# Tail of the expert-output accumulation: the last two weight tiles are folded together per output part, and the final residual add and store run in five parts

A Trainium2 kernel in raw Bass, reviewed for correctness before it was run.

## The reference

~~~python
import math
import jax, jax.numpy as jnp
from jax import lax
import numpy as np
D_MODEL = 1024
BATCH = 1
SEQ = 256
DEPTH = 1
HEAD_DIM = 64
NSA_HEADS = 8
NSA_GROUPS = 2
NSA_HPG = NSA_HEADS // NSA_GROUPS
CMP_LEN = 32
CMP_STRIDE = 16
CMP_HIDDEN = 256
SEL_BLOCK = 64
SEL_TOPN = 16
WINDOW = 512
SB_HEADS = 8
Q_BLOCK = 128
ROPE_THETA = 10000.0
PEER_HEADS = 8
PEER_NKEYS = 128
PEER_N_EXPERTS = PEER_NKEYS * PEER_NKEYS
PEER_QDIM = 256
PEER_TOPK = 16
PEER_CHUNK = 128
EPS = 1e-6
NEG = -1e30
NSA_W = NSA_HEADS * HEAD_DIM
KV_W = NSA_GROUPS * HEAD_DIM
SB_W = SB_HEADS * HEAD_DIM
IN_WIDTH = NSA_W + 6 * KV_W + 3 * NSA_HEADS + 3 * SB_W + 2 * D_MODEL
kernel_name = "hybrid_nsa_stickbreaking_peer_block"
def rms_norm(x, g):
    xf = x.astype(jnp.float32)
    return xf * lax.rsqrt(jnp.mean(xf * xf, axis=-1, keepdims=True) + EPS) * g.astype(jnp.float32)
def rope(x, pos):
    half = HEAD_DIM // 2
    freqs = ROPE_THETA ** (-jnp.arange(half, dtype=jnp.float32) / half)
    ang = pos.astype(jnp.float32)[:, None] * freqs[None, :]
    cos, sin = jnp.cos(ang), jnp.sin(ang)
    x1, x2 = x[..., :half], x[..., half:]
    return jnp.concatenate([x1 * cos - x2 * sin, x2 * cos + x1 * sin], axis=-1)
def compress(tok, pos_emb, w1, w2):
    s = tok.shape[2]
    nc = (s - CMP_LEN) // CMP_STRIDE + 1
    idx = jnp.arange(nc)[:, None] * CMP_STRIDE + jnp.arange(CMP_LEN)[None, :]
    blocks = tok[:, :, idx] + pos_emb.astype(jnp.float32)
    flat = blocks.reshape(blocks.shape[0], blocks.shape[1], nc, CMP_LEN * HEAD_DIM)
    return jax.nn.gelu(flat @ w1) @ w2
def token_mixers(xn, w_in, q_norm_g, k_norm_g, cmp_pos_k, cmp_pos_v, cmp_k_w1, cmp_k_w2,
                 cmp_v_w1, cmp_v_w2, w_branch_nsa, w_branch_sb, w_out):
    b, s, _ = xn.shape
    scale = 1.0 / math.sqrt(HEAD_DIM)
    pos = jnp.arange(s)
    proj = xn @ w_in
    c0 = NSA_W
    c1 = c0 + 6 * KV_W
    c2 = c1 + 3 * NSA_HEADS
    c3 = c2 + 3 * SB_W
    q_n, kv_n, g_n, qkv_sb, br_g = jnp.split(proj, [c0, c1, c2, c3], axis=-1)
    q = q_n.reshape(b, s, NSA_GROUPS, NSA_HPG, HEAD_DIM).transpose(0, 2, 3, 1, 4)
    q = rope(rms_norm(q, q_norm_g), pos)
    kv = kv_n.reshape(b, s, 6, NSA_GROUPS, HEAD_DIM).transpose(2, 0, 3, 1, 4)
    k_c, v_c, k_s, v_s, k_w, v_w = kv[0], kv[1], kv[2], kv[3], kv[4], kv[5]
    nc = (s - CMP_LEN) // CMP_STRIDE + 1
    cmp_end = jnp.arange(nc) * CMP_STRIDE + CMP_LEN - 1
    kc = rope(rms_norm(compress(k_c, cmp_pos_k, cmp_k_w1, cmp_k_w2), k_norm_g[0]), cmp_end)
    vc = compress(v_c, cmp_pos_v, cmp_v_w1, cmp_v_w2)
    k_s = rope(rms_norm(k_s, k_norm_g[1]), pos)
    k_w = rope(rms_norm(k_w, k_norm_g[2]), pos)
    ns = s // SEL_BLOCK
    n_sel = min(SEL_TOPN, ns)
    ks_blocks = k_s.reshape(b, NSA_GROUPS, ns, SEL_BLOCK, HEAD_DIM)
    vs_blocks = v_s.reshape(b, NSA_GROUPS, ns, SEL_BLOCK, HEAD_DIM)
    pad = ((0, 0), (0, 0), (WINDOW, 0), (0, 0))
    kw_pad = jnp.pad(k_w, pad)
    vw_pad = jnp.pad(v_w, pad)
    g_nsa = jax.nn.sigmoid(g_n.reshape(b, s, 3, NSA_GROUPS, NSA_HPG).transpose(2, 0, 3, 4, 1))
    c_start = jnp.arange(nc) * CMP_STRIDE
    j_start = jnp.arange(ns) * SEL_BLOCK
    overlap = jnp.clip(jnp.minimum(c_start[:, None] + CMP_LEN, j_start[None, :] + SEL_BLOCK)
                       - jnp.maximum(c_start[:, None], j_start[None, :]), 0).astype(jnp.float32) / CMP_LEN
    bi = jnp.arange(b)[:, None, None, None]
    gi = jnp.arange(NSA_GROUPS)[None, :, None, None]
    blk = jnp.arange(ns)
    sb = qkv_sb.reshape(b, s, 3, SB_HEADS, HEAD_DIM).transpose(2, 0, 3, 1, 4)
    q_sb, k_sb, v_sb = sb[0], sb[1], sb[2]
    def block_fn(bidx):
        t0 = bidx * Q_BLOCK
        t = t0 + jnp.arange(Q_BLOCK)
        qb = lax.dynamic_slice_in_dim(q, t0, Q_BLOCK, axis=3)
        sc = jnp.einsum('bghtd,bgcd->bghtc', qb, kc) * scale
        cmask = cmp_end[None, :] <= t[:, None]
        has_c = (t >= CMP_LEN - 1).astype(jnp.float32)[:, None]
        pc = jax.nn.softmax(jnp.where(cmask, sc, NEG), axis=-1) * has_c
        o_cmp = jnp.einsum('bghtc,bgcd->bghtd', pc, vc)
        imp = jnp.einsum('bghtc,cj->bgtj', pc, overlap)
        cur = t // SEL_BLOCK
        forced = (blk[None, :] == 0) | (blk[None, :] == cur[:, None]) | (blk[None, :] == cur[:, None] - 1)
        valid = blk[None, :] * SEL_BLOCK <= t[:, None]
        score = jnp.where(forced, 1e4, jnp.where(valid, imp, -1e4))
        _, sel = lax.top_k(score, n_sel)
        ks_g = ks_blocks[bi, gi, sel]
        vs_g = vs_blocks[bi, gi, sel]
        ss = jnp.einsum('bghtd,bgtnld->bghtnl', qb, ks_g) * scale
        spos = sel[..., None] * SEL_BLOCK + jnp.arange(SEL_BLOCK)
        smask = spos <= t[None, None, :, None, None]
        ps = jax.nn.softmax(jnp.where(smask[:, :, None], ss, NEG), axis=(-2, -1))
        o_sel = jnp.einsum('bghtnl,bgtnld->bghtd', ps, vs_g)
        kwb = lax.dynamic_slice_in_dim(kw_pad, t0, WINDOW + Q_BLOCK, axis=2)
        vwb = lax.dynamic_slice_in_dim(vw_pad, t0, WINDOW + Q_BLOCK, axis=2)
        wpos = t0 - WINDOW + jnp.arange(WINDOW + Q_BLOCK)
        wmask = (wpos[None, :] >= 0) & (wpos[None, :] <= t[:, None]) & (wpos[None, :] > t[:, None] - WINDOW)
        sw = jnp.einsum('bghtd,bgkd->bghtk', qb, kwb) * scale
        pw = jax.nn.softmax(jnp.where(wmask, sw, NEG), axis=-1)
        o_win = jnp.einsum('bghtk,bgkd->bghtd', pw, vwb)
        gb = lax.dynamic_slice_in_dim(g_nsa, t0, Q_BLOCK, axis=4)[..., None]
        o_nsa = gb[0] * o_cmp + gb[1] * o_sel + gb[2] * o_win
        qsb = lax.dynamic_slice_in_dim(q_sb, t0, Q_BLOCK, axis=2)
        z = jnp.einsum('bhtd,bhsd->bhts', qsb, k_sb) * scale
        m = pos[None, :] < t[:, None]
        l1m = jnp.where(m, jax.nn.log_sigmoid(-z), 0.0)
        after = lax.cumsum(l1m, axis=3, reverse=True) - l1m
        a_w = jnp.where(m, jnp.exp(jax.nn.log_sigmoid(z) + after), 0.0)
        o_sb = jnp.einsum('bhts,bhsd->bhtd', a_w, v_sb)
        return o_nsa, o_sb
    o_nsa_all, o_sb_all = lax.map(block_fn, jnp.arange(s // Q_BLOCK))
    o_nsa = o_nsa_all.transpose(1, 0, 4, 2, 3, 5).reshape(b, s, NSA_W)
    o_sb = o_sb_all.transpose(1, 0, 3, 2, 4).reshape(b, s, SB_W)
    gate_a, gate_b = jnp.split(jax.nn.sigmoid(br_g), 2, axis=-1)
    merged = gate_a * (o_nsa @ w_branch_nsa) + gate_b * (o_sb @ w_branch_sb)
    return merged @ w_out
def peer(xn, wq, subkeys, u, v):
    d = xn.shape[-1]
    tokens = xn.reshape(-1, PEER_CHUNK, d)
    def chunk_fn(xc):
        q = (xc @ wq).reshape(PEER_CHUNK, PEER_HEADS, 2, PEER_QDIM // 2)
        sc = jnp.einsum('thpd,pkd->thpk', q, subkeys)
        sv, si = lax.top_k(sc, PEER_TOPK)
        cand = sv[:, :, 0, :, None] + sv[:, :, 1, None, :]
        cv, ci = lax.top_k(cand.reshape(PEER_CHUNK, PEER_HEADS, PEER_TOPK * PEER_TOPK), PEER_TOPK)
        i1 = jnp.take_along_axis(si[:, :, 0], ci // PEER_TOPK, axis=-1)
        i2 = jnp.take_along_axis(si[:, :, 1], ci % PEER_TOPK, axis=-1)
        e = i1 * PEER_NKEYS + i2
        g = jax.nn.softmax(cv.astype(jnp.float32), axis=-1)
        act = jax.nn.gelu(jnp.einsum('td,thkd->thk', xc, u[e]))
        return jnp.einsum('thk,thkd->td', g * act, v[e])
    return lax.map(chunk_fn, tokens).reshape(xn.shape)
def setup_inputs(seed: int = 0) -> dict:
    key = jax.random.key(seed)
    ks = jax.random.split(key, 20)
    f = jnp.float32
    nrm = lambda k, shape, sc: jax.random.normal(k, shape, f) * sc
    L = DEPTH
    return {
        "x": nrm(ks[0], (BATCH, SEQ, D_MODEL), 1.0),
        "norm1_g": 1.0 + nrm(ks[1], (L, D_MODEL), 0.02),
        "w_in": nrm(ks[2], (L, D_MODEL, IN_WIDTH), D_MODEL ** -0.5),
        "q_norm_g": 1.0 + nrm(ks[3], (L, HEAD_DIM), 0.02),
        "k_norm_g": 1.0 + nrm(ks[4], (L, 3, HEAD_DIM), 0.02),
        "cmp_pos_k": nrm(ks[5], (L, CMP_LEN, HEAD_DIM), 0.1),
        "cmp_pos_v": nrm(ks[6], (L, CMP_LEN, HEAD_DIM), 0.1),
        "cmp_k_w1": nrm(ks[7], (L, CMP_LEN * HEAD_DIM, CMP_HIDDEN), (CMP_LEN * HEAD_DIM) ** -0.5),
        "cmp_k_w2": nrm(ks[8], (L, CMP_HIDDEN, HEAD_DIM), CMP_HIDDEN ** -0.5),
        "cmp_v_w1": nrm(ks[9], (L, CMP_LEN * HEAD_DIM, CMP_HIDDEN), (CMP_LEN * HEAD_DIM) ** -0.5),
        "cmp_v_w2": nrm(ks[10], (L, CMP_HIDDEN, HEAD_DIM), CMP_HIDDEN ** -0.5),
        "w_branch_nsa": nrm(ks[11], (L, NSA_W, D_MODEL), NSA_W ** -0.5),
        "w_branch_sb": nrm(ks[12], (L, SB_W, D_MODEL), SB_W ** -0.5),
        "w_out": nrm(ks[13], (L, D_MODEL, D_MODEL), D_MODEL ** -0.5),
        "norm2_g": 1.0 + nrm(ks[14], (L, D_MODEL), 0.02),
        "peer_w_query": nrm(ks[15], (L, D_MODEL, PEER_HEADS * PEER_QDIM), D_MODEL ** -0.5),
        "peer_subkeys": nrm(ks[16], (L, 2, PEER_NKEYS, PEER_QDIM // 2), (PEER_QDIM // 2) ** -0.5),
        "peer_u": nrm(ks[17], (L, PEER_N_EXPERTS, D_MODEL), D_MODEL ** -0.5),
        "peer_v": nrm(ks[18], (L, PEER_N_EXPERTS, D_MODEL), 0.5),
    }
def reference(x, norm1_g, w_in, q_norm_g, k_norm_g, cmp_pos_k, cmp_pos_v, cmp_k_w1, cmp_k_w2,
              cmp_v_w1, cmp_v_w2, w_branch_nsa, w_branch_sb, w_out, norm2_g, peer_w_query,
              peer_subkeys, peer_u, peer_v):
    h = x.astype(jnp.float32)
    for l in range(DEPTH):
        xn = rms_norm(h, norm1_g[l])
        h = h + token_mixers(xn, w_in[l], q_norm_g[l], k_norm_g[l], cmp_pos_k[l], cmp_pos_v[l],
                             cmp_k_w1[l], cmp_k_w2[l], cmp_v_w1[l], cmp_v_w2[l],
                             w_branch_nsa[l], w_branch_sb[l], w_out[l])
        hn = rms_norm(h, norm2_g[l])
        h = h + peer(hn, peer_w_query[l], peer_subkeys[l], peer_u[l], peer_v[l])
    return h.astype(x.dtype)
_drawn_inputs = setup_inputs
def setup_inputs(seed=0):
    import zlib
    import numpy as np
    out = dict(_drawn_inputs(seed))
    spreads = {}
    factors = {'q_norm_g': 4.612, 'k_norm_g': 5.526, 'cmp_pos_k': 2.995}
    for name, (base, spread) in spreads.items():
        noise = np.random.default_rng([zlib.crc32(name.encode()), seed]).standard_normal(out[name].shape)
        drawn = base * np.exp(spread * noise) if base else spread * noise
        out[name] = __import__('jax').numpy.asarray(drawn.astype(out[name].dtype))
    for name, factor in factors.items():
        out[name] = (out[name] * factor).astype(out[name].dtype)
    return out
~~~

## The kernel before

This version passed the check below.

Parts that the change does not touch are left out, as marked.

~~~python
from contextlib import ExitStack
import numpy as np
import concourse.bass as bass
from concourse import mybir
F32 = mybir.dt.float32
F32R = mybir.dt.float32r
U32 = mybir.dt.uint32
ALU = mybir.AluOpType
ACT = mybir.ActivationFunctionType
AXX = mybir.AxisListType.X
P = 128
D = 1024
T = 256
TB = T // P
KT = D // P
HD = 64
NH = 8
NG = 2
NC_ = (T - 32) // 16 + 1
CL = 32
CH = 256
TOPK = 16
NK = 128
NBLK = 128
EPS = 1e-6
NEG = -1e30
SCALE = 0.125
T_KC, T_VC = 0, 1
T_KV, T_Q = (2, 3, 5, 7), (10, 12, 14, 16)
T_W1 = (4, 6, 8, 9, 11, 13, 15, 17)
T_QSB, T_KSB = 18, 22
T_VSB = 26
T_GATE = 30
T_BR = 46
T_WQ = 62
N_PRE = 78
N_ALL = N_PRE + 2 * NBLK
RING = 4
SPLIT = 3
UNROLL = 12
WARM = 3
ROUTER = 62
NGRP = T // 4
HALF = NBLK // 2
EARLY = 7
TILES_KEYS, TILES_PAIRS = 14, 25
TILES_NUMBERS = ROUTER - 2 - TILES_KEYS - TILES_PAIRS
PARAMS = dict(g2=8, qg=64, kgc=64, kgs=128, posk=16, posv=16, w2k=128, w2v=128, subk=256, gw=192)
CONSTS = dict(cos=128, sin=128, cosc=64, sinc=64, tri=128, ones=128, mask=384 + 2 * NC_, msb=384, hasc=1, fold=32)
KEPT = dict(ident=128, iota=128, iota16=16, g1=8)
# ... lines 51 to 56 left out
PAR, NPAR = offsets(PARAMS)
CST, NCST = offsets(CONSTS)
KEP, NKEP = offsets(KEPT)
def build(nc, x_d, wpre_d, u_d, v_d, par_d, cst_d, kep_d, out_d):
    with ExitStack() as ctx:
        def sb(name, shape, dt=F32):
            return ctx.enter_context(nc.sbuf_tensor(name, shape, dt))
        def sem(name):
            return ctx.enter_context(nc.semaphore(name))
        bank = [ctx.enter_context(nc.psum_tensor(f"bank{i}", [P, 512], F32)) for i in range(8)]
        u_bank = (bank[4], bank[5], bank[3])
        big = sb("big", [P, NBLK * T])
        raw = sb("raw", [P, RING, 1024])
        hi = sb("hi", [P, SPLIT, 1024], F32R)
        lo = sb("lo", [P, SPLIT, 1024], F32R)
        xhi = sb("xhi", [P, 8, T], F32R)
        xlo = sb("xlo", [P, 8, T], F32R)
        auxh = sb("auxh", [P, SPLIT * T], F32R)
        auxl = sb("auxl", [P, SPLIT * T], F32R)
        kep = sb("kep", [P, NKEP])
        eT = sb("eT", [P, 3, T])
        gw2 = sb("gw2", [P, T, 2], F32R)
        same = sb("same", [P, 2, 4, HALF])
        oneA = sb("oneA", [P, 2, 4, 2, HALF], F32R)
        gsum = sb("gsum", [P, HALF, 4])
        oneB = sb("oneB", [P, 2, 4, P], F32R)
        flatA, flatB = (oneA[:, :, :, :, :].rearrange("p q t r k -> p (q t r k)"),
                        oneB[:, :, :, :].rearrange("p q t k -> p (q t k)"))
        flatG = gw2[:, :, :].rearrange("p t r -> p (t r)")
        ohi = [flat[:, z * T:(z + 1) * T] for flat, n in ((flatB, 4), (auxh, 3), (flatG, 1)) for z in range(n)]
        olo = [flat[:, z * T:(z + 1) * T] for flat, n in ((flatA, 4), (auxl, 3)) for z in range(n)] + [flatG[:, T:2 * T]]
        out_parts = ((0, 4, flatB, flatA), (4, 3, auxh[:, :], auxl[:, :]), (7, 1, flatG[:, 0:T], flatG[:, T:2 * T]))
        mixh, mixl = xhi[:, 0:2, :], xlo[:, 0:2, :]
        pieces = [flat[:, z * T:(z + 1) * T] for flat, n in (
            (flatB, 4), (flatA, 4), (auxh, 3), (auxl, 3), (gw2[:, :, :].rearrange("p t r -> p (t r)"), 2)) for z in range(n)]
        xqh, xql = pieces[:KT], pieces[KT:]
        gwh, gwl = (gw2[:, :, :].rearrange("p t r -> p (t r)")[:, z * 192:(z + 1) * 192] for z in range(2))
        at = [0]
        def carve(n, start=None):
            if start is not None:
                at[0] = start
            a = at[0]
            at[0] += n
            assert at[0] <= NBLK * T
            return big[:, a:a + n]
        h = carve(TB * D).rearrange("p (b d) -> p b d", b=TB)
        par = carve(NPAR)
        cst = carve(NCST)
        def pv(k):
            a, n = PAR[k]
            return par[:, a:a + n]
        def cv_(k):
            a, n = CST[k]
            return cst[:, a:a + n]
        ident = kep[:, KEP["ident"][0]:KEP["ident"][0] + P]
        iota = kep[:, KEP["iota"][0]:KEP["iota"][0] + P]
        iota16 = kep[:, KEP["iota16"][0]:KEP["iota16"][0] + 16]
        g1 = kep[:, KEP["g1"][0]:KEP["g1"][0] + 8]
        xs = carve(TB * D).rearrange("p (b d) -> p b d", b=TB)
        st = carve(64)
        eps = carve(1)
        gcq, gsq = (carve(128).rearrange("p (b d) -> p b d", b=2) for _ in range(2))
        gck, gsk = (carve(256).rearrange("p (b s d) -> p b s d", b=2, s=2) for _ in range(2))
        gcc, gsc = carve(64), carve(64)
        nrm_at = at[0]
        nrm_n, nrm_a, nrm_b, nrm_q, nrm_c = carve(512), carve(512), carve(512), carve(512), carve(128)
        qrot = carve(1024).rearrange("p (b c) -> p b c", b=2)
        krdup = carve(1024).rearrange("p (b s c) -> p b s c", b=2, s=4)
# ... lines 125 to 182 left out
        N = {}
# ... lines 184 to 189 left out
        def splits(n):
            return n - sum(w < n for w in T_W1)
        def slot(n):
            return splits(n) % SPLIT
        def slot_user(n):
            m = n - 1
            while not is_split(m) or splits(m) > splits(n) - SPLIT:
                m -= 1
            return m
# ... lines 199 to 202 left out
        def mix_splits(i):
            first = branch_tile(i) + SPLIT
            return range(first, first + (1 if i == 0 else 3 if i == 7 else 2))
        def each_tile(eng, count, body):
            steps = count // UNROLL
            if steps > 1:
# ... lines 209 to 211 left out
                for j in range(count - steps * UNROLL):
                    body(steps, j)
            else:
                for j in range(count):
                    body(0, j)
        block = ctx.enter_context(nc.Block())
        @block.sync
        def _(sp):
            for b in range(TB):
                sp.dma_start(h[:, b, :], x_d[b * P:(b + 1) * P, :]).then_inc(x_in[b], 16)
            sp.dma_start(kep[:, :], kep_d).then_inc(kep_in, 16)
            def load(slot, src):
                sp.dma_start(raw[:, slot, :], src).then_inc(loaded[slot], 16)
            load(0, wpre_d[0])
            load(1, wpre_d[1])
            sp.dma_start(par, par_d).then_inc(par_in, 16)
            load(2, wpre_d[2])
            sp.dma_start(cst, cst_d).then_inc(cst_in, 16)
            load(3, wpre_d[3])
            w1_between = {5: (0, 1), 7: (2, 3), 10: (4, 5), 12: (6,), 14: (7,)}
            for n in range(RING, T_QSB + RING):
                if is_split(n):
                    sp.wait_ge(lo_done, splits(n) - RING + 1)
                    load(splits(n) % RING, wpre_d[n])
                for z in w1_between.get(n, ()):
                    sp.dma_start(w1[:, z, :], wpre_d[T_W1[z]]).then_inc(w1_in[z], 16)
            def stream(src, first, at_, count):
                def one(i, j):
                    sp.wait_ge(lo_done, i * UNROLL + splits(first + at_ + j - RING + 1))
                    load(splits(first + at_ + j) % RING,
                         src[bass.ds(i * UNROLL + (at_ + j), 1)].rearrange("a p c -> (a p) c"))
                each_tile(sp, count, one)
            begin = T_QSB + RING
            stream(wpre_d, 0, begin, T_WQ + 8 - begin)
            sp.wait_ge(S("h_sum"), 2 * TB)
            for b in range(TB):
                sp.dma_start(out_d[b * P:(b + 1) * P, :], h[:, b, :]).then_inc(S("h_saved"), 16)
            stream(wpre_d, 0, T_WQ + 8, N_PRE - T_WQ - 8)
            stream(u_d, N_PRE, 0, NBLK)
            stream(v_d, N_PRE + NBLK, 0, HALF)
            sp.wait_ge(S("h_saved"), 16 * TB)
            sp.wait_ge(tile_used, N_PRE + NBLK + T // 32)
            for b in range(TB):
                sp.dma_start(h[:, b, :], out_d[b * P:(b + 1) * P, :]).then_inc(S("h_back"), 16)
            stream(v_d, N_PRE + NBLK, HALF, HALF)
            for b in range(TB):
                for f in range(2):
                    c = slice(f * 512, (f + 1) * 512)
                    sp.wait_ge(S("out_ready"), 2 * b + f + 1)
                    sp.dma_start(out_d[b * P:(b + 1) * P, c], h[:, b, c]).then_inc(S("stored"), 16)
            sp.wait_ge(S("stored"), 32 * TB)
        @block.tensor
        def _(pe):
            def need(n):
                pe.wait_ge(hi_done, splits(n + 1))
                pe.wait_ge(lo_done, splits(n + 1))
            def tposed(n, out, x_ready=None):
                need(n)
                s = slot(n)
                for k in range(KT):
                    if x_ready is not None:
                        pe.wait_ge(S("xlo_ready"), x_ready + k + 1)
                    xh, xl = (xhi[:, k, :], xlo[:, k, :]) if n < T_WQ else (xqh[k], xql[k])
                    wh, wl = hi[:, s, k * P:(k + 1) * P], lo[:, s, k * P:(k + 1) * P]
                    pe.matmul(out, wh, xh, start=(k == 0), stop=False)
                    pe.matmul(out, wh, xl, start=False, stop=False)
                    m = pe.matmul(out, wl, xh, start=False, stop=(k == KT - 1))
                m.then_inc(tile_used, 1)
            def tposed_low_last(n, out):
                s = slot(n)
                pe.wait_ge(hi_done, splits(n + 1))
                xx = [(xhi[:, k, :], xlo[:, k, :]) if n < T_WQ else (xqh[k], xql[k]) for k in range(KT)]
                for k, (xh, xl) in enumerate(xx):
                    wh = hi[:, s, k * P:(k + 1) * P]
                    pe.matmul(out, wh, xh, start=(k == 0), stop=False)
                    pe.matmul(out, wh, xl, start=False, stop=False)
                pe.wait_ge(lo_done, splits(n + 1))
                for k, (xh, _) in enumerate(xx):
                    m = pe.matmul(out, lo[:, s, k * P:(k + 1) * P], xh, start=False, stop=(k == KT - 1))
                m.then_inc(tile_used, 1)
            def normal(n, i, outs):
                need(n)
                s = slot(n)
                for b in range(TB):
                    for kk in range(2):
                        k = 2 * i + kk
                        wh, wl = hi[:, s, kk * 512:kk * 512 + 512], lo[:, s, kk * 512:kk * 512 + 512]
                        xh, xl = xhi[:, k, b * P:(b + 1) * P], xlo[:, k, b * P:(b + 1) * P]
                        pe.matmul(outs[b], xh, wh, start=(k == 0), stop=False)
                        pe.matmul(outs[b], xh, wl, start=False, stop=False)
                        m = pe.matmul(outs[b], xl, wh, start=False, stop=(k == KT - 1))
                m.then_inc(tile_used, 1)
            def transpose_x():
                for b in range(TB):
                    pe.wait_ge(S("xs_ready"), b + 1)
                    for k in range(KT):
                        m = pe.matmul(bank[4 + k // 2][:, (k % 2) * T + b * P:(k % 2) * T + (b + 1) * P],
                                      h[:, b, k * P:(k + 1) * P], xs[:, b, 0:P], start=True, stop=True)
                        if b and k % 2:
                            m.then_inc(S("xT_ready"), 1)
            def transpose_h():
# ... lines 313 to 332 left out
            def compress(w, i):
# ... lines 334 to 339 left out
                for jj in range(4):
                    a = w * 480 + (4 * i + jj) * 30
                    m = pe.matmul(bank[1 + w][32 * jj:32 * jj + 32, 0:CH], stok[:, a:a + 32],
                                  w1[:, 4 * w + i, jj * CH:(jj + 1) * CH], start=(i == 0), stop=(i == 3))
                m.then_inc(tile_used, 1)
            def gate_logits():
                pe.wait_ge(S("gw_split"), 1)
# ... lines 347 to 476 left out
            def log_sums(p):
                pe.wait_ge(S("l_masked"), p + 1)
                for i in range(2):
                    L = stick_l[:, i, :]
# ... lines 481 to 532 left out
            def branch(i):
# ... lines 534 to 540 left out
                for br in range(2):
# ... lines 542 to 544 left out
                    for k in range(4):
# ... lines 546 to 549 left out
                        m = pe.matmul(out, wl, ohi[4 * br + k], start=False, stop=(k == 3))
                m.then_inc(tile_used, 1)
            branch(0)
            for i in range(8):
# ... lines 554 to 571 left out
                else:
                    for f in range(2):
                        for b in range(TB):
# ... lines 575 to 577 left out
                            if 2 * f + b < 3:
                                m.then_inc(S("mixed"), 1)
                m.then_inc(tile_used, 1)
            def key_scores(j):
                pe.wait_ge(S("bank45_read"), j + 1)
# ... lines 583 to 592 left out
            for i in range(NH):
# ... lines 594 to 597 left out
                for p_ in range(2):
                    out = bank[4 + i % 2][:, p_ * T:(p_ + 1) * T]
                    if i == 0 and p_ == 1:
                        tposed_low_last(T_WQ + 1, out)
                    else:
                        tposed(T_WQ + 2 * i + p_, out, x_ready=KT if i + p_ == 0 else None)
                if i == 1:
                    rstd_rows()
                if i >= 1:
                    key_scores(i - 1)
            V0 = N_PRE + NBLK
            def loop_need(i, n):
                pe.wait_ge(hi_done, i * UNROLL + splits(n + 1))
                pe.wait_ge(lo_done, i * UNROLL + splits(n + 1))
            def u_tile(i, j, base):
                n, pair = N_PRE + base + j, (base + j) // 2
                if (base + j) % 2 == 0:
                    pe.wait_ge(S("bank45_read"), i * (UNROLL // 2) + (pair + NH - 2))
                loop_need(i, n)
                s = slot(n)
                out = u_bank[pair % 3][:, ((base + j) % 2) * T:((base + j) % 2 + 1) * T]
                for k in range(KT):
                    wh, wl = hi[:, s, k * P:(k + 1) * P], lo[:, s, k * P:(k + 1) * P]
                    pe.matmul(out, wh, xhi[:, k, :], start=(k == 0), stop=False)
                    pe.matmul(out, wh, xlo[:, k, :], start=False, stop=False)
                    m = pe.matmul(out, wl, xhi[:, k, :], start=False, stop=(k == KT - 1))
                m.then_inc(tile_used, 1)
            def g_group(i, j, base):
                g = base + j
                pe.wait_ge(S("oneA_ready"), i * UNROLL + (g + 1))
                pe.wait_ge(S("oneB_ready"), i * UNROLL + (g + 1))
                pe.wait_ge(S("bank67_read"), i * UNROLL + (g + 1))
                for t in range(4):
                    m = pe.matmul(bank[6 + g % 2][:, 2 * t * HALF:2 * (t + 1) * HALF], oneB[:, g % 2, t, :],
                                  oneA[:, g % 2, t, :, :], start=True, stop=True)
                m.then_inc(S("g_ready"), 1)
            pe.wait_ge(S("bank45_read"), NH - 1)
            pe.wait_ge(S("xn_lo"), KT)
            u_tile(0, 0, 0)
            key_scores(NH - 1)
            each_tile(pe, ROUTER - 1, lambda i, j: u_tile(i, j, 1))
            pe.wait_ge(S("key_numbers"), 32)
            for w, src in enumerate((i1f, i2f)):
                for b in range(TB):
                    m = pe.transpose(bank[6][:, w * T + b * P:w * T + (b + 1) * P], src[:, b * P:(b + 1) * P], ident)
            m.then_inc(S("keysT"), 1)
            pe.wait_ge(S("router"), 1)
            for b in range(TB):
                m = pe.transpose(bank[7][:, b * P:(b + 1) * P], gwt[:, b * P:(b + 1) * P], ident)
            m.then_inc(S("routerT"), 1)
            for j in range(ROUTER, HALF):
                u_tile(0, j, 0)
            def g_and_u(i, j):
                g_group(i, j, 0)
                u_tile(i, j, HALF)
            each_tile(pe, NGRP, g_and_u)
            g_group(0, 0, NGRP)
            def v_tile(i, j, base, first=False, last=False, parts=None):
                n = V0 + base + j
                s, z = slot(n), n % SPLIT
                loop_need(i, n)
                if parts is None:
                    pe.wait_ge(S("wlo_done"), i * UNROLL + (base + j + 1))
                for b in range(TB):
                    if parts is not None:
                        pe.wait_ge(S("wlo_done" if b else "wlo_tokens"), base + j + 1 if b else parts)
                    c0 = z * T + b * P
                    wh, wl = auxh[:, c0:c0 + P], auxl[:, c0:c0 + P]
                    three = ((wh, hi), (wh, lo), (wl, hi))
                    if not last:
                        for st_, (a_, w_) in enumerate(three):
                            for f in range(2):
                                m = pe.matmul(bank[2 * b + f][:, :], a_, w_[:, s, f * 512:(f + 1) * 512],
                                              start=(first and st_ == 0), stop=False, skip_group_check=True)
                    else:
                        for f in range(2):
                            for st_, (a_, w_) in enumerate(three):
                                m = pe.matmul(bank[2 * b + f][:, :], a_, w_[:, s, f * 512:(f + 1) * 512],
                                              start=False, stop=(st_ == 2), skip_group_check=True)
                            m.then_inc(S("sum_ready"), 1)
                if not last:
                    m.then_inc(tile_used, 1)
            def g_and_v(i, j):
                g_group(i, j, NGRP + 1)
                v_tile(i, j, 1)
            v_tile(0, 0, 0, first=True, parts=1)
            each_tile(pe, NGRP - 1, g_and_v)
            v_tile(0, 0, HALF, parts=2)
            each_tile(pe, HALF - 2, lambda i, j: v_tile(i, j, HALF + 1))
            v_tile(0, 0, NBLK - 1, last=True)
        @block.scalar
        def _(act):
            own = [0]
            def link(ins):
                own[0] += 1
                ins.then_inc(act_step, 1)
                act.wait_ge(act_step, own[0])
            def split_hi(n):
                act.wait_ge(loaded[splits(n) % RING], 16 * (splits(n) // RING + 1))
                if n >= SPLIT:
                    act.wait_ge(tile_used, slot_user(n) + 1)
                act.activation(hi[:, slot(n), :], raw[:, splits(n) % RING, :], ACT.Copy).then_inc(hi_done, 1)
            def squares(b):
                act.activation(xs[:, b, :], h[:, b, :], ACT.Square, accum_out=st[:, b:b + 1]).then_inc(S("sq"), 1)
            def rstd(u, v):
                act.wait_ge(S("var"), u)
                link(act.activation(v, v, ACT.Ln))
                act.activation(v, v, ACT.Exp, scale=-0.5).then_inc(S("rs"), 1)
            def x_hi(k, which):
                act.wait_ge(S("xT_ready"), (which * KT + k) // 2 + 1)
                act.activation(xhi[:, k, :] if which == 0 else xqh[k], bank[4 + k // 2][:, (k % 2) * T:(k % 2 + 1) * T],
                               ACT.Copy, scale=(g1 if which == 0 else pv("g2"))[:, k:k + 1]).then_inc(S("xhi_ready"), 1)
            def xn_hi(k):
                act.wait_ge(S("xn"), k + 1)
                act.activation(xhi[:, k, :], xn[:, k % 2, :], ACT.Copy).then_inc(S("xn_hi"), 1)
            LN_EXP, GELU = "natural_log_exp_and_others", "gelu_apprx_tanh_and_others"
            act.preload_act_table_set(LN_EXP)
            for b in range(TB):
                act.wait_ge(x_in[b], 16)
                squares(b)
# ... lines 718 to 728 left out
            for n in (2, 3, 5, 7, 10, 12):
                split_hi(n)
            act.wait_ge(tile_used, T_KV[3] + 1)
            for b in range(TB):
                m = act.activation(nrm_a[:, b * T:(b + 1) * T], bank[6 + b][:, 0:T], ACT.Square)
# ... lines 734 to 737 left out
            def hidden_parts(w):
                act.wait_ge(tile_used, T_W1[4 * w + 3] + 1)
                act.activation(hparts[:, w, :], bank[1 + w][:, 0:CH], ACT.Copy).then_inc(S("hid_parts"), 1)
            act.wait_ge(S("gn_ready"), 1)
# ... lines 742 to 747 left out
            split_hi(19)
            act.wait_ge(tile_used, T_Q[3] + 1)
            act.wait_ge(S("krot"), 1)
            for b in range(TB):
# ... lines 752 to 763 left out
            def qksb_out(i):
                act.wait_ge(tile_used, T_QSB + 2 * i + 2)
                dst = (qsbT if i < 2 else ksbT)[:, 2 * (i % 2):2 * (i % 2) + 2, :]
                act.activation(dst, bank[(0, 3)[i % 2]][:, :].rearrange("p (a t) -> p a t", a=2), ACT.Copy,
                               scale=SCALE if i < 2 else 1.0).then_inc(S("qksb_out"), 1)
            split_hi(22)
            qksb_out(0)
# ... lines 771 to 808 left out
            def gate_exp(g):
                act.wait_ge(tile_used, T_GATE + g + 1)
                act.activation(gates[:, g, :], bank[0][:, 0:T], ACT.Exp,
                               scale=-1.0).then_inc(S("gate_exp"), 1)
# ... lines 813 to 865 left out
            for i in range(8):
                act.wait_ge(S("merged"), i + 1)
                if i >= 2:
                    act.wait_ge(tile_used, out_tile(i - 2) + 1)
                act.activation(mixh[:, i % 2, :], mrg[:, i % 2, 512:768],
                               ACT.Copy).then_inc(S("mrg_hi"), 1)
# ... lines 872 to 896 left out
            def loop_hi(i, n):
                act.wait_ge(loaded[splits(n) % RING], i * (16 * (UNROLL // RING)) + 16 * (splits(n) // RING + 1))
                act.wait_ge(tile_used, i * UNROLL + (n - SPLIT + 1))
                act.activation(hi[:, slot(n), :], raw[:, splits(n) % RING, :], ACT.Copy).then_inc(hi_done, 1)
            def gelu_pair(i, j, base):
                if (base + j) % 2:
                    act.wait_ge(tile_used, i * UNROLL + (N_PRE + base + j + 1))
                    act.activation(big[:, bass.ds(i * (UNROLL * T) + (base + j - 1) * T, 2 * T)],
                                   u_bank[(base + j) // 2 % 3][:, :], ACT.Gelu_apprx_tanh).then_inc(S("bank45_read"), 1)
# ... lines 906 to 992 left out
        def _(dve):
# ... lines 994 to 1010 left out
            def norm_block(b):
                ssq, v, y, t = (st[:, c + b:c + b + 1] for c in (0, 2, 8, 4))
                dve.wait_ge(S("sq"), b + 1)
                dve.tensor_scalar(v, ssq, 1.0 / D, EPS, ALU.mult, ALU.add).then_inc(S("var0"), 1)
                dve.wait_ge(S("var0"), b + 1)
                dve.wait_ge(S("rs0"), b + 1)
# ... lines 1017 to 1046 left out
            def windows(w):
                dve.wait_ge(tile_used, w + 1)
                pos = pv("posk" if w == 0 else "posv")
                for g in range(NG):
# ... lines 1051 to 1081 left out
            split_lo(12)
            def rotate(p_, n, a_, b_, src, y, gc, gs, outs, done):
                nh = src.shape[1]
                yb = y.unsqueeze(2).broadcast_to([p_, nh, HD])
# ... lines 1086 to 1099 left out
            def gate_values():
# ... lines 1101 to 1107 left out
                link(m)
                dve.tensor_scalar(ggate[:, :, 4:5], ggate[:, :, 4:5], cv_("hasc"), None, ALU.mult).then_inc(S("gates_n"), 1)
            dve.wait_ge(S("sqk"), 1)
            link(dve.tensor_reduce(st[:, 48:56], heads(nrm_a, 8), AXX, ALU.add))
# ... lines 1112 to 1171 left out
            def mask_scores(p, br):
                q = p % 2
                dve.wait_ge(S("scores"), 2 * p + br + 1 if p else 2 - br)
                if p >= 2 and br == 0:
                    dve.wait_ge(S("cmpT"), 2 * (p - 1))
# ... lines 1177 to 1181 left out
            def maxima(p):
# ... lines 1183 to 1188 left out
                link(dve.tensor_reduce(att[:, q, :, 4:6], sm[q][:, :, 384:414].rearrange("p i (b c) -> p i b c", b=2),
                                       AXX, ALU.max))
                dve.tensor_scalar(att[:, q, :, 6:12], att[:, q, :, 0:6], -SCALE, None, ALU.mult).then_inc(S("negmax"), 1)
            def stick_logs(p):
                dve.wait_ge(S("softplus"), p + 1)
# ... lines 1194 to 1214 left out
            normalise(0, 0)
            dve.wait_ge(tile_used, T_VSB + 4)
            for b in range(TB):
                dve.tensor_copy(vsb[:, b, :], bank[6 + b][:, :]).then_inc(S("vsb_out"), 1)
# ... lines 1219 to 1252 left out
            for i in range(8):
                q = i % 2
                dve.wait_ge(S("gate_sig"), i + 1)
                dve.wait_ge(tile_used, branch_tile(i) + 1)
                if i >= 2:
                    dve.wait_ge(S("mrg_hi"), i - 1)
# ... lines 1259 to 1262 left out
                dve.wait_ge(S("mrg_read"), i + 1)
                dve.tensor_tensor(mrg[:, q, 512:768], mrg[:, q, 0:T], mrg[:, q, T:512], ALU.add).then_inc(S("merged"), 1)
                dve.wait_ge(S("mrg_hi"), i + 1)
                dve.tensor_tensor(mixl[:, q, :], mrg[:, q, 512:768],
# ... lines 1267 to 1269 left out
            for f in range(2):
                for b in range(TB):
                    if 2 * f + b < 3:
                        dve.wait_ge(S("mixed"), 2 * f + b + 1)
                    else:
                        dve.wait_ge(tile_used, T_WQ)
                    c = slice(f * 512, (f + 1) * 512)
                    dve.tensor_tensor(h[:, b, c], h[:, b, c], bank[2 * b + f][:, :], ALU.add).then_inc(S("h_sum"), 1)
            for k in range(KT):
                x_lo(k, 1)
# ... lines 1280 to 1300 left out
            def chains(ops):
                first = own[0]
                for k, op in enumerate(ops):
                    if k >= 2:
                        dve.wait_ge(dve_step, first + k - 1)
                    own[0] += 1
                    op().then_inc(dve_step, 1)
                dve.wait_ge(dve_step, own[0])
            def top16(pair, w_):
                ops = [lambda c=c, s_=s_, v_=v_: dve.max(v_[:, 0:8], s_) for c, (s_, v_) in enumerate(pair)]
                ops += [lambda c=c, s_=s_, v_=v_: dve.max_index(sti[c][:, 0:8], v_[:, 0:8], s_)
# ... lines 1312 to 1339 left out
            for c in range(0, 16, 2):
# ... lines 1341 to 1345 left out
                for x in range(2):
                    dve.tensor_scalar(sta[x], sti[x], 4, None, ALU.logical_shift_right).then_inc(S("pairs_chosen"), 1)
                    m = dve.tensor_scalar(stb[x], sti[x], 15, None, ALU.bitwise_and)
                link(m)
# ... lines 1350 to 1356 left out
            def sum_picked(c):
                dve.wait_ge(S("picked"), 2 * (c + 1))
                for side, dst in enumerate((i1f, i2f)):
                    dve.tensor_reduce(dst[:, c * 16:c * 16 + 16], eq[c % 2][side], AXX, ALU.add).then_inc(S("key_numbers"), 1)
            for c in range(16):
                if c >= 2:
# ... lines 1363 to 1391 left out
            def rows_a(i, j, base):
# ... lines 1393 to 1395 left out
                w_ = gw2[:, bass.ds(i * (4 * UNROLL) + 4 * (g % NGRP), 4), :].bitcast(F32)
                dve.tensor_tensor(oneA[:, g % 2, :, :, :], eq_, w_.unsqueeze(3).broadcast_to([P, 4, 2, HALF]),
                                  ALU.mult).then_inc(S("oneA_ready"), 1)
            def add_parts(i, j, base):
                g = base + j
                dve.wait_ge(S("g_ready"), i * UNROLL + (g + 1))
                dve.wait_ge(S("weighed"), i * UNROLL + (g + 1))
                parts = bank[6 + g % 2][:, :].rearrange("p (t r e) -> p e t r", t=4, r=2)
                dve.tensor_reduce(gsum[:, :, :], parts, AXX, ALU.add).then_inc(S("bank67_read"), 1)
            def weigh(i, j, base):
                g = base + j
                e0 = 0 if g < NGRP else HALF
                dve.wait_ge(S("bank67_read"), i * UNROLL + (g + 3))
                w4 = by_block[:, e0:e0 + HALF, bass.ds(i * (4 * UNROLL) + 4 * (g % NGRP), 4)]
# ... lines 1410 to 1425 left out
            dve.tensor_copy(gsum[:, 0, 0:1], eT[:, 2, 0:1]).then_inc(S("weighed"), 1)
            def group_step(i, j, base, keys=True, rows=True):
                add_parts(i, j, base)
                if keys:
                    keys_equal(i, j, base + 3)
                weigh(i, j, base)
                if rows:
                    rows_a(i, j, base + 2)
            def u_step_g(i, j):
                group_step(i, j, 0)
                loop_lo(i, N_PRE + HALF + j + SPLIT)
            each_tile(dve, NGRP - 4, u_step_g)
            for j in range(NGRP - 4, NGRP - 1):
                u_step_g(0, j)
            group_step(0, NGRP - 1, 0)
            V0 = N_PRE + NBLK
            add_parts(0, 0, NGRP)
            keys_equal(0, 0, NGRP + 3)
            dve.wait_ge(S("bank45_read"), NH + NBLK // 2)
            weigh(0, 0, NGRP)
            rows_a(0, 0, NGRP + 2)
            loop_lo(0, N_PRE + NBLK - 1 + SPLIT)
            def v_step_g(i, j):
                group_step(i, j, NGRP + 1)
                loop_lo(i, V0 + j + SPLIT)
            each_tile(dve, NGRP - 4, v_step_g)
            for j in range(NGRP - 4, NGRP - 1):
                group_step(0, j, NGRP + 1, keys=False, rows=j == NGRP - 4)
                loop_lo(0, V0 + j + SPLIT)
            loop_lo(0, V0 + NGRP - 1 + SPLIT)
            each_tile(dve, HALF - SPLIT, lambda i, j: loop_lo(i, V0 + HALF + j + SPLIT))
            dve.wait_ge(S("h_back"), 16 * TB)
            for b in range(TB):
                for f in range(2):
                    dve.wait_ge(S("sum_ready"), 2 * b + f + 1)
                    c = slice(f * 512, (f + 1) * 512)
                    dve.tensor_tensor(h[:, b, c], h[:, b, c], bank[2 * b + f][:, :], ALU.add).then_inc(S("out_ready"), 1)
        @block.gpsimd
        def _(pool):
            msb = cv_("msb").unsqueeze(1).broadcast_to([P, 2, 384])
            for p in range(4):
                pool.wait_ge(S("z_read"), p + 1)
                if p == 0:
                    pool.wait_ge(S("probs"), 2)
                if p:
                    pool.wait_ge(S("after"), p)
                pool.tensor_tensor(stick_l, stick_x, msb, ALU.mult).then_inc(S("l_masked"), 1)
                pool.wait_ge(S("x_exp"), p + 1)
                if p:
                    pool.wait_ge(S("osb"), p)
                pool.tensor_tensor(stick_a, stick_x, msb, ALU.mult).then_inc(S("a_ready"), 1)
            def xn_lo(k):
                pool.wait_ge(S("xn_hi"), k + 1)
                pool.tensor_tensor(xlo[:, k, :], xn[:, k % 2, :], xhi[:, k, :].bitcast(F32),
                                   ALU.subtract).then_inc(S("xn_lo"), 1)
            pool.wait_ge(S("rB"), 1)
            for k in range(KT):
                if k >= 2:
                    pool.wait_ge(S("xn_lo"), k - 1)
                pool.tensor_tensor(xn[:, k % 2, :], xqh[k].bitcast(F32), xql[k].bitcast(F32), ALU.add).then_inc(S("xn_sum"), 1)
                if k:
                    xn_lo(k - 1)
                pool.wait_ge(S("xn_sum"), k + 1)
                pool.tensor_tensor(xn[:, k % 2, :], xn[:, k % 2, :], rB, ALU.mult).then_inc(S("xn"), 1)
            xn_lo(KT - 1)
            pool.wait_ge(S("keys_chosen"), 1)
            for c in range(16):
# ... lines 1493 to 1496 left out
                pool.tensor_tensor(stg[c % 4].rearrange("p (a b) -> p a b", a=16), s1, s2,
                                   ALU.add).then_inc(S("pair_sums"), 1)
            for c in range(16):
                for side in range(2):
# ... lines 1501 to 1514 left out
            distances(0, 1, 0)
            each_tile(pool, NGRP - 2, lambda i, j: distances(i, j, 2))
            V0 = N_PRE + NBLK
            def w_lo(i, b):
                s = (V0 + b) % SPLIT
                pool.wait_ge(S("whi_done"), i * UNROLL + (b + 1))
                pool.tensor_tensor(auxl[:, s * T:(s + 1) * T], big[:, bass.ds(i * (UNROLL * T) + b * T, T)],
                                   auxh[:, s * T:(s + 1) * T].bitcast(F32), ALU.subtract).then_inc(S("wlo_done"), 1)
            def w_lo_tokens(b, tb, ready, count, done):
                pool.wait_ge(S(ready), count)
                c0 = (V0 + b) % SPLIT * T + tb * P
                pool.tensor_tensor(auxl[:, c0:c0 + P], big[:, b * T + tb * P:b * T + (tb + 1) * P],
                                   auxh[:, c0:c0 + P].bitcast(F32), ALU.subtract).then_inc(S(done), 1)
            def w_lo_behind_rows(i, j):
                pool.wait_ge(S("oneA_ready"), i * UNROLL + (NGRP + SPLIT + j + 1))
# ... lines 1530 to 1620 left out
def kernel(**inputs):
# ... lines 1622 to 1629 left out
    args = [nc.dram_tensor(k, x.shape, mybir.dt.from_np(x.dtype), kind="ExternalInput").ap() for k, x in arrays.items()]
    args.append(nc.dram_tensor("out_d", (T, D), F32, kind="ExternalOutput").ap())
# ... lines 1632 to 1635 left out
~~~

## The change

The final stretch of the kernel should overlap better. The tensor engine used to finish the last weight tile bank by bank; now it takes the last two tiles together for each output part, so that the first part is complete earlier and the residual add and store start sooner. The last 512 columns are cut into two pieces of 256, which makes the add and store left after the final matmul smaller. One list, `out_parts_v`, drives the matmuls, the adds and the stores, so all three walk the parts in the same order.

~~~diff
--- before.py
+++ after.py
@@ -90,8 +90,9 @@
         pieces = [flat[:, z * T:(z + 1) * T] for flat, n in (
             (flatB, 4), (flatA, 4), (auxh, 3), (auxl, 3), (gw2[:, :, :].rearrange("p t r -> p (t r)"), 2)) for z in range(n)]
         xqh, xql = pieces[:KT], pieces[KT:]
         gwh, gwl = (gw2[:, :, :].rearrange("p t r -> p (t r)")[:, z * 192:(z + 1) * 192] for z in range(2))
+        out_parts_v = ((0, 0, 512), (0, 512, 512), (1, 0, 512), (1, 512, 256), (1, 768, 256))
         at = [0]
         def carve(n, start=None):
             if start is not None:
                 at[0] = start
@@ -253,14 +254,12 @@
             sp.wait_ge(tile_used, N_PRE + NBLK + T // 32)
             for b in range(TB):
                 sp.dma_start(h[:, b, :], out_d[b * P:(b + 1) * P, :]).then_inc(S("h_back"), 16)
             stream(v_d, N_PRE + NBLK, HALF, HALF)
-            for b in range(TB):
-                for f in range(2):
-                    c = slice(f * 512, (f + 1) * 512)
-                    sp.wait_ge(S("out_ready"), 2 * b + f + 1)
-                    sp.dma_start(out_d[b * P:(b + 1) * P, c], h[:, b, c]).then_inc(S("stored"), 16)
-            sp.wait_ge(S("stored"), 32 * TB)
+            for z, (b, c, w) in enumerate(out_parts_v):
+                sp.wait_ge(S("out_ready"), z + 1)
+                sp.dma_start(out_d[b * P:(b + 1) * P, c:c + w], h[:, b, c:c + w]).then_inc(S("stored"), 16)
+            sp.wait_ge(S("stored"), 16 * len(out_parts_v))
         @block.tensor
         def _(pe):
             def need(n):
                 pe.wait_ge(hi_done, splits(n + 1))
@@ -651,9 +650,9 @@
                 g_group(i, j, 0)
                 u_tile(i, j, HALF)
             each_tile(pe, NGRP, g_and_u)
             g_group(0, 0, NGRP)
-            def v_tile(i, j, base, first=False, last=False, parts=None):
+            def v_tile(i, j, base, first=False, parts=None):
                 n = V0 + base + j
                 s, z = slot(n), n % SPLIT
                 loop_need(i, n)
                 if parts is None:
@@ -663,29 +662,35 @@
                         pe.wait_ge(S("wlo_done" if b else "wlo_tokens"), base + j + 1 if b else parts)
                     c0 = z * T + b * P
                     wh, wl = auxh[:, c0:c0 + P], auxl[:, c0:c0 + P]
                     three = ((wh, hi), (wh, lo), (wl, hi))
-                    if not last:
-                        for st_, (a_, w_) in enumerate(three):
-                            for f in range(2):
-                                m = pe.matmul(bank[2 * b + f][:, :], a_, w_[:, s, f * 512:(f + 1) * 512],
-                                              start=(first and st_ == 0), stop=False, skip_group_check=True)
-                    else:
+                    for st_, (a_, w_) in enumerate(three):
                         for f in range(2):
-                            for st_, (a_, w_) in enumerate(three):
-                                m = pe.matmul(bank[2 * b + f][:, :], a_, w_[:, s, f * 512:(f + 1) * 512],
-                                              start=False, stop=(st_ == 2), skip_group_check=True)
-                            m.then_inc(S("sum_ready"), 1)
-                if not last:
-                    m.then_inc(tile_used, 1)
+                            m = pe.matmul(bank[2 * b + f][:, :], a_, w_[:, s, f * 512:(f + 1) * 512],
+                                          start=(first and st_ == 0), stop=False, skip_group_check=True)
+                m.then_inc(tile_used, 1)
+            def last_two():
+                for b, c, w in out_parts_v:
+                    for j in (NBLK - 2, NBLK - 1):
+                        n = V0 + j
+                        s, z = slot(n), n % SPLIT
+                        if (b, c) == (0, 0):
+                            loop_need(0, n)
+                            pe.wait_ge(S("wlo_done"), j + 1)
+                        c0 = z * T + b * P
+                        wh, wl = auxh[:, c0:c0 + P], auxl[:, c0:c0 + P]
+                        for st_, (a_, w_) in enumerate(((wh, hi), (wh, lo), (wl, hi))):
+                            m = pe.matmul(bank[2 * b + c // 512][:, c % 512:c % 512 + w], a_, w_[:, s, c:c + w],
+                                          start=False, stop=(j == NBLK - 1 and st_ == 2), skip_group_check=True)
+                    m.then_inc(S("sum_ready"), 1)
             def g_and_v(i, j):
                 g_group(i, j, NGRP + 1)
                 v_tile(i, j, 1)
             v_tile(0, 0, 0, first=True, parts=1)
             each_tile(pe, NGRP - 1, g_and_v)
             v_tile(0, 0, HALF, parts=2)
-            each_tile(pe, HALF - 2, lambda i, j: v_tile(i, j, HALF + 1))
-            v_tile(0, 0, NBLK - 1, last=True)
+            each_tile(pe, HALF - 3, lambda i, j: v_tile(i, j, HALF + 1))
+            last_two()
         @block.scalar
         def _(act):
             own = [0]
             def link(ins):
@@ -1454,13 +1459,12 @@
                 loop_lo(0, V0 + j + SPLIT)
             loop_lo(0, V0 + NGRP - 1 + SPLIT)
             each_tile(dve, HALF - SPLIT, lambda i, j: loop_lo(i, V0 + HALF + j + SPLIT))
             dve.wait_ge(S("h_back"), 16 * TB)
-            for b in range(TB):
-                for f in range(2):
-                    dve.wait_ge(S("sum_ready"), 2 * b + f + 1)
-                    c = slice(f * 512, (f + 1) * 512)
-                    dve.tensor_tensor(h[:, b, c], h[:, b, c], bank[2 * b + f][:, :], ALU.add).then_inc(S("out_ready"), 1)
+            for z, (b, c, w) in enumerate(out_parts_v):
+                dve.wait_ge(S("sum_ready"), z + 1)
+                dve.tensor_tensor(h[:, b, c:c + w], h[:, b, c:c + w], bank[2 * b + c // 512][:, c % 512:c % 512 + w],
+                                  ALU.add).then_inc(S("out_ready"), 1)
         @block.gpsimd
         def _(pool):
             msb = cv_("msb").unsqueeze(1).broadcast_to([P, 2, 384])
             for p in range(4):
~~~

## The check

The check is the build for the chip, then a run in the instruction-level simulator with its race detector on. The run must end, and the outputs must be finite and agree with the reference within bounds. The ways it can end:

A. it passes
B. a data race: two accesses to the same memory (SBUF, PSUM or DRAM) that nothing orders, a PSUM bank conflict among them
C. a semaphore race: a wait that different increments can meet, or an increment or clear that is not ordered with a wait and can change what the wait sees
D. deadlock or hang: instructions wait on each other for ever, whether the build finds the cycle, the simulator stops, or the run times out
E. NaN or inf turns up in an output or on the way
F. wrong values: finite, but they differ from the reference by more than the check allows
G. a read of memory that was never written or still holds another tile's data, or an access out of bounds
H. the build refuses the kernel: no space, an operand or instruction that the hardware rules do not allow, or a check of the builder such as low-precision accumulation
I. the chip stops the program with an error

## The review, before the run

**Tile coverage.** `v_tile(0, 0, HALF, parts=2)` takes tile 64. `each_tile(pe, HALF - 3, ...)` with base 65 takes 61 tiles (five trips of 12, then one), which are 65 to 125. `last_two` takes 126 and 127, so no tile is lost or doubled.

**`tile_used`.** Tile 125 raises it to V0+126, and tiles 126 and 127 do not raise it. The last `hi` split is for n = V0+127 and waits for `n - SPLIT + 1` = V0+125. The `auxh` slots also have depth 3, so their last reuse should need the same value. The sync engine's `N_PRE + NBLK + T // 32` is V0+8. No visible wait needs V0+127.

**Slots in flight together.** Tiles 126 and 127 differ in `slot(n)` and in `n % SPLIT`. Both are therefore resident, and nothing is split after them. Filling 127's slot needs only tile 124 retired, so `last_two` cannot deadlock.

**Operand waits.** At part (0, 0) each tile runs `loop_need(0, n)` and waits for `wlo_done` at 127 and 128, the totals needed before. Later parts follow in order on the same engine.

**Semaphores.** `sum_ready` and `out_ready` each get five increments, against waits of 1 to 5 in the same list order. `stored` ends at 5 × 16 = 80, which is the value of `16 * len(out_parts_v)`. That wait covers the full total, so DMA completion order does not matter.

**Indices.** The parts cover 1024 columns of each block exactly. Part (1, 768, 256) maps to `bank[3][:, 256:512]` and `w_[:, s, 768:1024]`. The shapes agree, and 256-wide matmuls on these dtypes already exist in `u_tile`.

**Accumulation.** All of `last_two` uses `start=False`, so no written bits are cleared. The half-bank `stop` flags sit under `skip_group_check=True`. The fp32 summation order does not change.

**DRAM.** `h_back` completes before the adds, and each store waits for its add. The final stores into `out_d` are therefore ordered after the reload.

**PSUM banks at the tail.** This is the place that deserves the least trust. `bank[2 * b + c // 512]` sends parts 0, 1 and 2 to banks 0, 1 and 2, but both parts 3 and 4 to bank 3.

After the sixth matmul of part 3 the tensor engine raises `sum_ready` to 4 and goes straight on to part 4. It then writes `bank[3][:, 256:512]` on all 128 partitions.

The vector engine's `dve.wait_ge(S("sum_ready"), z + 1)` with z = 3 passes at that same value, and it reads `bank[3][:, 0:256]`. Nothing makes part 4's matmuls wait for `out_ready`, and the read does not wait for `sum_ready` 5.

The columns are disjoint, but the bank and all four quadrants are shared. The Trainium skill's "PSUM — Partial Sum Buffer" says that two engines in one bank and quadrant collide even at different columns, and that semaphores must guard by bank.

The overlap in time is real. If a 256-column matmul takes about 107 ns warm, part 4's six take about 640 ns. By the skill's VectorE cost formula, the 512-wide add of part 2 takes (120+512)/0.96, about 660 ns. It ends about when part 3 is ready, and the 256-wide add then takes about 390 ns. That falls inside part 4's writes.

The old code avoided this. It finished each of the four banks completely before its increment, so the vector engine read one bank while the tensor engine wrote another. Elsewhere `u_tile` and `gelu_pair` hand over both halves of a bank together, and `transpose_x` signals only once a bank's two halves are done.

The remaining doubt is whether the race detector works by bank or only by overlapping bytes. By bytes alone, everything here is ordered.

Chances: A 21%, B 71%, C 1%, D 2%, E 0.5%, F 1.5%, G 1%, H 1.5%, I 0.5%.

Forecast: B.

## The result

The version failed with a data race.

~~~text
PsumBankConflict: PSUM bank conflict (core 0): DVE READ(bank3) and the earlier PE WRITE(bank3) both use PSUM bank 3, partitions 0-31, and nothing orders them: the earlier instruction is PE instruction #6939 and engine DVE is only synchronized with PE instructions through #6933. Two engines may not access one 2048-byte PSUM bank within the same 32-partition quadrant at the same time, reads included and whether or not their bytes overlap (here partitions 0-127 on PE and 0-127 on DVE): the bank is one single-ported RAM per partition and the hardware does not arbitrate. On trn2 the NEFF runs to completion and NRT reports TRAINIUM_NC_ERROR_TYPE_PSUM_COLLISION (NRT_EXEC_COMPLETED_WITH_ERR, code 1004), a colliding read can return corrupted data and a colliding Activation or DVE write is mostly dropped; measured for every pairing of a PE write, an Activation read or write and a DVE read or write in one block, clean across quadrants and across banks. Order the two with a semaphore wait, or put them on different banks. (neuron-cc's scheduler fences such pairs, in a pass concourse does not run; Tile serializes the accesses to each PSUM bank.)
Prior Instruction I-4594 :  PE Matmult out=[dt.float32@bank3_set+256:[[512, 128], [1, 256]]] in=[dt.float32r@hi_set+1792:[[3072, 128], [1, 256]], dt.float32r@auxl_set+128:[[768, 128], [1, 128]]] start_tensor_calc=False stop_tensor_calc=True tile_size=(128, 128) tile_position=(0, 0)  update:S[sum_ready]++1
Current Instruction I-8775 : DVE TensorTensor wait:S[sum_ready]>=4 out=[dt.float32@big_set+1536:[[32768, 128], [1, 256]]] in=[dt.float32@big_set+1536:[[32768, 128], [1, 256]], dt.float32@bank3_set:[[512, 128], [1, 256]]] op=AluOpType.add  update:S[out_ready]++1
~~~

## The repair

A later version passed the same check. Against the failing version:

~~~diff
--- before.py
+++ after.py
@@ -85,19 +85,19 @@
         flatG = gw2[:, :, :].rearrange("p t r -> p (t r)")
         ohi = [flat[:, z * T:(z + 1) * T] for flat, n in ((flatB, 4), (auxh, 3), (flatG, 1)) for z in range(n)]
         olo = [flat[:, z * T:(z + 1) * T] for flat, n in ((flatA, 4), (auxl, 3)) for z in range(n)] + [flatG[:, T:2 * T]]
         out_parts = ((0, 4, flatB, flatA), (4, 3, auxh[:, :], auxl[:, :]), (7, 1, flatG[:, 0:T], flatG[:, T:2 * T]))
         mixh, mixl = xhi[:, 0:2, :], xlo[:, 0:2, :]
         pieces = [flat[:, z * T:(z + 1) * T] for flat, n in (
             (flatB, 4), (flatA, 4), (auxh, 3), (auxl, 3), (gw2[:, :, :].rearrange("p t r -> p (t r)"), 2)) for z in range(n)]
         xqh, xql = pieces[:KT], pieces[KT:]
         gwh, gwl = (gw2[:, :, :].rearrange("p t r -> p (t r)")[:, z * 192:(z + 1) * 192] for z in range(2))
-        out_parts_v = ((0, 0, 512), (0, 512, 512), (1, 0, 512), (1, 512, 256), (1, 768, 256))
+        out_parts_v = ((0, 0, 512), (0, 512, 512), (1, 0, 512), (1, 512, 512))
         at = [0]
         def carve(n, start=None):
             if start is not None:
                 at[0] = start
             a = at[0]
             at[0] += n
             assert at[0] <= NBLK * T
             return big[:, a:a + n]
         h = carve(TB * D).rearrange("p (b d) -> p b d", b=TB)
~~~

## Why

**The fault.** The table `out_parts_v` ends with `(1, 512, 256), (1, 768, 256)`. In `last_two` the output is `bank[2 * b + c // 512][:, c % 512:c % 512 + w]`. With b = 1 and c = 512 this is `bank[3][:, 0:256]`. With b = 1 and c = 768 it is `bank[3][:, 256:512]`. Counting parts from 0, parts 3 and 4 are two halves of one bank.

**The order of events.** Each part is six matmuls, two tiles times three products, and the sixth carries `m.then_inc(S("sum_ready"), 1)`.

1. The sixth matmul of part 3 raises `sum_ready` to 4.
2. The tensor engine continues with part 4. The `loop_need` and `wlo_done` waits run only under `if (b, c) == (0, 0)`, so nothing holds it before its six writes into bank 3.
3. The vector engine's add for z = 3 waits only for `sum_ready` to reach 4, then reads `bank[3][:, 0:256]`.

The read therefore has no order against any of part 4's six writes. Nothing on the tensor engine waits for `out_ready`.

**The message matches.**

- The vector instruction waits for `sum_ready>=4` and works on `big_set+1536`. That is h at b = 1, column 512 (1024 + 512), which is part 3.
- The tensor instruction writes `bank3_set+256` with `stop_tensor_calc=True`, which in `last_two` only tile 127's third product has.
- Tile 127 is n = 78 + 128 + 127 = 333. `splits(333)` is 325, slot 1, so the columns from 768 start at 1024 + 768 = 1792, as in `hi_set+1792`. Also 333 % 3 = 0, so b = 1 gives offset 128, as in `auxl_set+128`.
- The message says the vector engine is synchronized through #6933, and the conflicting write is #6939. The gap of six is exactly part 4.

The byte ranges are disjoint. The checker objects because bank and quadrants are shared, "whether or not their bytes overlap". It names partitions 0-31, but both accesses cover 0-127.

**The repair.** One line changes: the two 256-column entries become `(1, 512, 512)`. The four parts now map to banks 0, 1, 2 and 3, one each. When the vector engine reads a part's bank, all of that bank's matmuls are finished and the tensor engine writes only higher banks. The existing `sum_ready` wait then orders every pair. This is a cure, since the unordered pair no longer exists.

Nothing else was edited. The `sum_ready` waits, the adds, the stores and the final `16 * len(out_parts_v)` follow the table, so the final wait becomes 64 by itself. The rest of the change stays in the version that passed: `last_two`, the shorter `each_tile(pe, HALF - 3, ...)`, the dropped `tile_used` increment and the table-driven stores. None of those lines is the cause.

The price is that the last add and store are 512 columns wide again. Keeping two halves and making the part-3 add wait for `sum_ready` to reach 5 would also order the pair (not run). It would give up the early start of that add.

**Not settled.** The message shows a missing order, not how far the two instructions overlap in time. The run stopped here, so nothing shows what the failing version would have computed.

## On a chip

Yes, wherever the part-3 add overlaps part 4's matmuls in time. The Trainium skill's "PSUM — Partial Sum Buffer" says that a TensorE write and a VectorE read in one bank and quadrant raise `PSUM_COLLISION` even at disjoint columns, that the run completes with status 1004, and that colliding reads mostly get wrong data; the tool message gives the same error and says that a colliding read can return corrupted data. How often these two would overlap on the chip is not shown.

## The review in hindsight

The review named the fault and chose the right letter. The deciding step was to turn `bank[2 * b + c // 512]` into bank numbers for all five parts and see that parts 3 and 4 both give 3. It then found that "Nothing makes part 4's matmuls wait for `out_ready`, and the read does not wait for `sum_ready` 5." The message shows this pair, with the read at `sum_ready>=4` and the write six tensor-engine instructions past the last one that wait covers.

The remaining doubt, whether the detector goes by bank or by bytes, is answered by the message: by bank and 32-partition quadrant.

One sentence claims too much. "The overlap in time is real" rests on a supposed 107 ns per matmul, which is array time for 256 columns and leaves out weight loads. The run does not show the overlap. The verdict did not need it, because a missing order is enough for the checker.

The lines it called safe (tile coverage, `tile_used`, slots, the table-driven semaphore waits, accumulation flags) remain in the version that passed.

## What to carry to other kernels

When an output is cut into smaller pieces so that a reader can start earlier, compute the PSUM bank of every piece. If two pieces share a bank and quadrant, a semaphore raised after the first does not let another engine read it while the tensor engine goes on with the second, even at disjoint columns. Whether PSUM is handed over in whole banks or in pieces, check that the read is ordered against every write still to come in that bank. Correct semaphore counts and disjoint indices do not show that this order exists.
